# A change to a kernel

A Trainium2 kernel in Tile. Each change is traced through the code before it is run; then its result is given, and at the end why.

## The reference

~~~python
import jax, jax.numpy as jnp
from jax import lax
import numpy as np
D_MODEL = 1024
BATCH = 1
SEQ = 1024
DEPTH = 1
GRID_W = 64
HEAD_DIM = 64
D_MIX = D_MODEL
A_HEADS = 8
A_KV_HEADS = 2
B_HEADS = 8
A_WIDTH = A_HEADS * HEAD_DIM
A_KV_WIDTH = A_KV_HEADS * HEAD_DIM
B_WIDTH = B_HEADS * HEAD_DIM
SPLITS = (A_WIDTH, A_KV_WIDTH, A_KV_WIDTH, A_WIDTH, B_WIDTH, B_WIDTH, B_WIDTH, B_WIDTH)
D_IN = sum(SPLITS)
Q_BLOCK = 128
AXIS_DIM = HEAD_DIM // 2
ROPE_PAIRS = AXIS_DIM // 2
ROPE_THETA = 10000.0
NA_KH = 8
NA_KW = 16
NA_COL_BLOCK = 16
NA_BAND = NA_COL_BLOCK + NA_KW
EPS = 1e-6
kernel_name = "hymba_gqa_axialrope_natten_encoder"
def _rmsnorm(x, gain):
    x32 = x.astype(jnp.float32)
    y = x32 * lax.rsqrt(jnp.mean(x32 * x32, axis=-1, keepdims=True) + EPS)
    return (y * gain.astype(jnp.float32)).astype(x.dtype)
def _axial_rope_tables(seq, dtype):
    t = jnp.arange(seq, dtype=jnp.int32)
    row = (t // GRID_W).astype(jnp.float32)
    col = (t % GRID_W).astype(jnp.float32)
    inv = ROPE_THETA ** (-jnp.arange(ROPE_PAIRS, dtype=jnp.float32) * (2.0 / AXIS_DIM))
    ang_r = row[:, None] * inv[None, :]
    ang_c = col[:, None] * inv[None, :]
    ang = jnp.concatenate([ang_r, ang_r, ang_c, ang_c], axis=-1)
    return jnp.cos(ang)[:, None, :].astype(dtype), jnp.sin(ang)[:, None, :].astype(dtype)
def _rotate_half_axial(x):
    shp = x.shape
    xr = x.reshape(shp[:-1] + (2, 2, ROPE_PAIRS))
    x1 = xr[..., 0, :]
    x2 = xr[..., 1, :]
    return jnp.stack([-x2, x1], axis=-2).reshape(shp)
def _gqa_blocked(q, k, v):
    b, s, h, d = q.shape
    hk = k.shape[2]
    g = h // hk
    nb = s // Q_BLOCK
    qb = q.reshape(b, nb, Q_BLOCK, hk, g, d).transpose(1, 0, 2, 3, 4, 5)
    scale = d ** -0.5
    def block(qi):
        sc = jnp.einsum('bqkgd,bskd->bkgqs', qi, k).astype(jnp.float32) * scale
        p = jax.nn.softmax(sc, axis=-1).astype(v.dtype)
        return jnp.einsum('bkgqs,bskd->bqkgd', p, v)
    o = lax.map(block, qb)
    return o.transpose(1, 0, 2, 3, 4, 5).reshape(b, s, h * d)
def _neighbourhood_attn(q, k, v, rpb):
    b, s, h, d = q.shape
    rows = s // GRID_W
    kh = min(NA_KH, rows)
    n_cb = GRID_W // NA_COL_BLOCK
    qg = q.reshape(b, rows, GRID_W, h, d)
    kg = k.reshape(b, rows, GRID_W, h, d)
    vg = v.reshape(b, rows, GRID_W, h, d)
    c = np.arange(GRID_W)
    col_start = np.clip(c - NA_KW // 2, 0, GRID_W - NA_KW)
    band_start = np.clip(np.arange(n_cb) * NA_COL_BLOCK - NA_KW // 2, 0, GRID_W - NA_BAND)
    band_cols = band_start[:, None] + np.arange(NA_BAND)[None, :]
    qc = c.reshape(n_cb, NA_COL_BLOCK)
    qcs = col_start.reshape(n_cb, NA_COL_BLOCK)
    kc = band_cols[:, None, :]
    col_valid = (kc >= qcs[..., None]) & (kc < qcs[..., None] + NA_KW)
    col_idx = np.clip(kc - qc[..., None] + (NA_KW - 1), 0, 2 * NA_KW - 2)
    rpb_col = rpb[:, :, col_idx]
    mask = jnp.asarray(col_valid[:, :, None, :])
    scale = d ** -0.5
    def row_block(args):
        r, q_row = args
        r0 = jnp.clip(r - kh // 2, 0, rows - kh)
        k_rows = lax.dynamic_slice_in_dim(kg, r0, kh, axis=1)
        v_rows = lax.dynamic_slice_in_dim(vg, r0, kh, axis=1)
        k_band = jnp.take(k_rows, band_cols, axis=2)
        v_band = jnp.take(v_rows, band_cols, axis=2)
        qb = q_row.reshape(b, n_cb, NA_COL_BLOCK, h, d)
        sc = jnp.einsum('bjqhd,bkjchd->bhjqkc', qb, k_band).astype(jnp.float32) * scale
        row_idx = r0 + jnp.arange(kh) - r + (NA_KH - 1)
        bias = rpb_col[:, row_idx].transpose(0, 2, 3, 1, 4)
        sc = jnp.where(mask, sc + bias.astype(jnp.float32), -jnp.inf)
        p = jax.nn.softmax(sc, axis=(-2, -1)).astype(v.dtype)
        o = jnp.einsum('bhjqkc,bkjchd->bjqhd', p, v_band)
        return o.reshape(b, GRID_W, h * d)
    o = lax.map(row_block, (jnp.arange(rows), qg.transpose(1, 0, 2, 3, 4)))
    return o.transpose(1, 0, 2, 3).reshape(b, s, h * d)
def setup_inputs(seed: int = 0) -> dict:
    key = jax.random.key(seed)
    ks = jax.random.split(key, 9)
    x = jax.random.normal(ks[0], (BATCH, SEQ, D_MODEL), jnp.float32)
    norm_gain = 1.0 + 0.02 * jax.random.normal(ks[1], (DEPTH, D_MODEL), jnp.float32)
    w_in = jax.random.normal(ks[2], (DEPTH, D_MODEL, D_IN), jnp.float32) * D_MODEL ** -0.5
    q_norm_a = 1.0 + 0.02 * jax.random.normal(ks[3], (DEPTH, HEAD_DIM), jnp.float32)
    k_norm_a = 1.0 + 0.02 * jax.random.normal(ks[4], (DEPTH, HEAD_DIM), jnp.float32)
    na_rpb = 0.02 * jax.random.normal(ks[5], (DEPTH, B_HEADS, 2 * NA_KH - 1, 2 * NA_KW - 1), jnp.float32)
    w_out = jax.random.normal(ks[6], (DEPTH, D_MIX, D_MODEL), jnp.float32) * D_MIX ** -0.5
    final_norm_gain = 1.0 + 0.02 * jax.random.normal(ks[7], (D_MODEL,), jnp.float32)
    return {"x": x, "norm_gain": norm_gain, "w_in": w_in, "q_norm_a": q_norm_a,
            "k_norm_a": k_norm_a, "na_rpb": na_rpb, "w_out": w_out,
            "final_norm_gain": final_norm_gain}
def reference(x, norm_gain, w_in, q_norm_a, k_norm_a, na_rpb, w_out, final_norm_gain):
    b, s, _ = x.shape
    cos, sin = _axial_rope_tables(s, x.dtype)
    split_at = [int(v) for v in np.cumsum(SPLITS)[:-1]]
    for l in range(DEPTH):
        h = _rmsnorm(x, norm_gain[l])
        proj = h @ w_in[l]
        q_a, k_a, v_a, g_a, q_b, k_b, v_b, g_b = jnp.split(proj, split_at, axis=-1)
        q_a = _rmsnorm(q_a.reshape(b, s, A_HEADS, HEAD_DIM), q_norm_a[l])
        k_a = _rmsnorm(k_a.reshape(b, s, A_KV_HEADS, HEAD_DIM), k_norm_a[l])
        q_a = q_a * cos + _rotate_half_axial(q_a) * sin
        k_a = k_a * cos + _rotate_half_axial(k_a) * sin
        v_a = v_a.reshape(b, s, A_KV_HEADS, HEAD_DIM)
        o_a = _gqa_blocked(q_a, k_a, v_a) * jax.nn.silu(g_a)
        o_b = _neighbourhood_attn(q_b.reshape(b, s, B_HEADS, HEAD_DIM),
                                  k_b.reshape(b, s, B_HEADS, HEAD_DIM),
                                  v_b.reshape(b, s, B_HEADS, HEAD_DIM), na_rpb[l])
        o_b = o_b * jax.nn.silu(g_b)
        mixed = jnp.concatenate([o_a, o_b], axis=-1)
        x = x + mixed @ w_out[l]
    return _rmsnorm(x, final_norm_gain)
_drawn_inputs = setup_inputs
def setup_inputs(seed=0):
    import zlib
    import numpy as np
    out = dict(_drawn_inputs(seed))
    spreads = {}
    factors = {'norm_gain': 8.0,
     'q_norm_a': 8.0,
     'k_norm_a': 8.0,
     'na_rpb': 34.614,
     'final_norm_gain': 8.194}
    for name, (base, spread) in spreads.items():
        noise = np.random.default_rng([zlib.crc32(name.encode()), seed]).standard_normal(out[name].shape)
        drawn = base * np.exp(spread * noise) if base else spread * noise
        out[name] = __import__('jax').numpy.asarray(drawn.astype(out[name].dtype))
    for name, factor in factors.items():
        out[name] = (out[name] * factor).astype(out[name].dtype)
    return out
~~~

## The kernel

This version passes the check below. Parts that the changes do not touch are left out, as marked.

~~~python
from contextlib import ExitStack
import numpy as np
import concourse.bass as bass
import concourse.tile as tile
from concourse import mybir
from concourse._compat import with_exitstack
F32 = mybir.dt.float32
F16 = mybir.dt.float16
BF16 = mybir.dt.bfloat16
AF = mybir.ActivationFunctionType
OP = mybir.AluOpType
AX = mybir.AxisListType
PSUM = bass.MemoryType.PSUM
P = 128
KC = 8
NU = 8
GC = 256
NH = 8
D = 64
NX = 4
BASE_A, BASE_B = (1.8, 2.6, 2.9), (0.8, 0.9, 1.0)
HAND = 6
SKEW_A, SKEW_B = 5, 5
FILL_A = [(4, 5.0), (7, 4.2)]
FILL_A_END = 3.6
CHUNKS_A = 264
FILL_B = []
FILL_B_END = 2.4
MORE = 40
SPLIT_AT = (8, 16, 24, 32, 40, 48, 56)
X2_BEHIND = {0: (0, 1), 1: (2,), 2: (3,), 3: (4,), 4: (5,), 5: (6,), 6: (7,)}
PREP = {2: 4, 3: 0, 4: 2}
NEG = -1.0e38
EPS = 1e-6
LN_P = 14.0 * float(np.log(2.0))
AREA, MIX = 34816, 51328
RING, VB1 = 5, 24576
SLOTS = {"both": (16384, 2048, 4), "qc": (24576, 2048, 2), "stg1": (28672, 2048, 3), "stg": (18432, 2048, 3),
         "t": (0, 1536, 5), "ptb": (7680, 1536, 5), "ob": (15360, 1024, 1), "th": (16384, 16512, 2), "tha": (32896, 2048, 1), "y": (16384, 2048, 1),
         "p32": (AREA + 14464, 1536, 2)}
ORDER = (0, 7, 1, 2, 3, 4, 5, 6)
KVA, QA, QB, KB, VB, GATE, GB = 0, 1, 3, 5, 7, 9, 11
ROW0 = [min(max(r - 4, 0), 8) for r in range(16)]
class Flow:
    def __init__(self):
        self.slot = 0
        self.due = {}
        self.queue = []
        self.credit = 0.0
        self.jobs = []
        self.base = None
        self.budget = {}
        self.left = {}
    def at(self, delay, pos, fn, *a):
        self.due.setdefault((self.slot + delay, pos), []).append((fn, a))
    def job(self, eng, cost, fn, *a, delay=1, late=1, key=None):
        self.jobs.append((late, self.slot + delay, self.number(), eng, cost, fn, a, key))
    def need(self, key, done):
        while not done():
            j = min((j for j in self.jobs if j[7] == key), key=lambda j: j[2])
            self.jobs.remove(j)
            self.left[j[3]] = self.left.get(j[3], 0.0) - j[4]
            j[5](*j[6])
    def number(self):
        self.count = getattr(self, "count", 0) + 1
        return self.count
    def urgent(self):
        for j in sorted((j for j in self.jobs if j[0] == 0), key=lambda j: j[2]):
            self.jobs.remove(j)
            j[5](*j[6])
    def work(self, eng):
        b = self.budget.get(eng)
        self.left[eng] = 1e9 if b is None else min(self.left.get(eng, 0.0), 0.5 * b) + b
        while True:
            due = sorted(j for j in self.jobs if j[3] == eng and j[1] <= self.slot and (j[0] == 0 or j[4] / 2 < self.left[eng]))
            if not due:
                return
            j = due[0]
            self.jobs.remove(j)
            self.left[eng] -= j[4]
            j[5](*j[6])
    def run(self, pos):
        for fn, a in self.due.pop((self.slot, pos), []):
            fn(*a)
    def add(self, *gens):
        self.queue += gens
    def fill(self, n):
        self.credit += n
        while self.credit >= 1.0 and self.queue:
            try:
                next(self.queue[0])
                self.credit -= 1.0
            except StopIteration:
                self.queue.pop(0)
        if not self.queue:
            self.credit = 0.0
# ... lines 97 to 115 left out
def kernel_body(ctx: ExitStack, tc: tile.TileContext, x: bass.AP, w: bass.AP, wo: bass.AP,
# ... lines 117 to 120 left out
    one = ctx.enter_context(tc.tile_pool(name="one", bufs=1))
    wraw = ctx.enter_context(tc.tile_pool(name="wraw", bufs=2))
    whl = ctx.enter_context(tc.tile_pool(name="whl", bufs=2))
    tiny = ctx.enter_context(tc.tile_pool(name="tiny", bufs=8))
    ps_s = ctx.enter_context(tc.tile_pool(name="ps_s", bufs=2, space=PSUM))
    ps_v = ctx.enter_context(tc.tile_pool(name="ps_v", bufs=2, space=PSUM))
    ps_p = ctx.enter_context(tc.tile_pool(name="ps_p", bufs=2, space=PSUM))
# ... lines 128 to 130 left out
    def dap(t, off, ap):
        return bass.AP(tensor=t.tensor, offset=t.offset + off, ap=ap)
    def rows_of(t, u, width, off, n):
        return dap(t, 8 * u * width + off, [[64 * width, 16], [width, 8], [1, n]])
    ar = one.tile([P, 16928], F32, name="ar")
    rq = one.tile([P, 9, 512], F32, name="rq").rearrange("p a b -> p (a b)")
    def carve(store, off, shape, dt):
        n = 4 if dt == F32 else 2
        t = store[:, off // 4:off // 4 + int(np.prod(shape)) * n // 4]
        t = t if n == 4 else t.bitcast(dt)
        if len(shape) == 1:
            return t
        names = "abcdef"[:len(shape)]
        return t.rearrange(f"p ({' '.join(names)}) -> p {' '.join(names)}", **dict(zip(names, shape)))
    def area(off, shape, dt):
        return carve(ar, off + 16384, shape, dt)
    turn = {}
    def slot(kind, shape, dt):
        off, size, n = SLOTS[kind]
        k = turn[kind] = turn.get(kind, -1) + 1
        off += k % n * size
        return area(off, shape[1:], dt) if off < AREA else carve(rq, off - AREA, shape[1:], dt)
    def w4(i, shape, dt, name):
        return carve(ar, i * 4096, shape[1:], dt)
    def r6(i, shape, dt, name):
        if i >= 2:
            return carve(rq, (i - 2) * 6144, shape[1:], dt)
        return one.tile(shape, dt, tag=f"r{i}", name=name)
    def tn(name, n=1, tag="t"):
        return tiny.tile([P, n], F32, tag=tag, name=name)
    raw, wp, late, x2 = {}, {}, {}, {}
    def load_w(g):
        raw[g] = wraw.tile([P, KC, GC], F32, tag="raw", name=f"raw{g}")
        if g in gate:
            pool.tensor_copy(raw[g][:, 0, :1], xr[gate[g]][:, 1:])
        pool.dma_start(raw[g], w[g] if g < 13 else wo[g - 13])
        if g >= 3:
            squares(g, 4)
    xts, gate = [], {}
    ones = area(0, [P], F32)[:1]
    grow = one.tile([P, 1024], F32, tag="gain", name="gain_i")[:1]
    gain = ps_s.tile([P, 1024], F32, tag="s", name="gain_p")
    dve.memset(ones, 1.0)
    mh = one.tile([P, NU], F32, name="mh")
    pool.memset(mh, -0.5)
    qkg = one.tile([P, 4, D], F32, name="qkg")
    def load_x(u):
        xts.append(w4(u % NX, [P, 1024], F32, f"x{u}"))
        (act if u == 0 else sp).dma_start(xts[u], rows_of(x, u, 1024, 0, 1024))
# ... lines 180 to 184 left out
    raw[0] = wraw.tile([P, KC, GC], F32, tag="raw", name="raw0")
# ... lines 186 to 188 left out
    raw[1] = wraw.tile([P, KC, GC], F32, tag="raw", name="raw1")
    def load_w1(*cs):
        for i in cs:
            sp.dma_start(raw[1][:, 2 * i:2 * i + 2], w[1, :, 2 * i:2 * i + 2])
    load_w1(*range(2))
    sm = one.tile([P, 96], F32, name="sm")
    S_, RC, EC = 0, 17, 34
    GX, GXI, GQ, GK, SCA = 51, 52, 53, 54, 55
    SCB, NSB, FB, VF = 56, 58, 60, 62
    G2 = 70
    NSA, SHA = 80, 81
    def col(i, n=1):
        return sm[:, i:i + n]
    def scale_gain():
        dve.tensor_reduce(out=col(GXI), in_=gain, axis=AX.X, op=OP.max, apply_absolute_value=True)
        dve.tensor_scalar(col(GXI), col(GXI), 1e-30, 2.0 ** -10, op0=OP.max, op1=OP.mult)
        dve.reciprocal(col(GX), col(GXI))
    tabs = one.tile([P, 4, NU, D], F32, tag="klo", name="tabs")
    def tables_in():
        sp.dma_start(qkg, dap(qk_gain, 0, [[0, P], [D, 4], [1, D]]))
        for k in range(2):
            sp.dma_start(tabs[:, k], rope[k])
# ... lines 211 to 223 left out
    def scale_tab(k):
        pool.tensor_tensor(tabs[:, k], tabs[:, k % 2], qkg[:, k:k + 1, :].to_broadcast([P, NU, D]), op=OP.mult)
    hT = [one.tile([P, KC, 1024], F16, tag=f"hT{i}", name=f"hT{i}") for i in range(2)]
    xhl, xr = {}, {}
    def x_sq(u, e):
        xhl[u] = carve(ar, MIX + 4096 * (u % 4), [2, 1024], F16)
        xr[u] = tn(f"xs{u}", 2, "xs")
        junk = xhl[u][:, 0].bitcast(BF16)
        if e is act:
            act.activation(junk, xts[u], AF.Square, accum_out=xr[u][:, :1])
        else:
            dve.tensor_tensor_reduce(out=junk, in0=xts[u], in1=xts[u], scale=1.0, scalar=0.0, op0=OP.mult,
                                     op1=OP.add, accum_out=xr[u][:, :1])
    def x_rs(u):
        t = xr[u]
        dve.tensor_scalar(t[:, :1], t[:, :1], 1.0 / 1024, EPS, op0=OP.mult, op1=OP.add)
        pool.tensor_tensor(t[:, 1:], t[:, :1], mh[:, :1], op=OP.pow)
        pool.tensor_tensor(t[:, 1:], t[:, 1:], col(GX), op=OP.mult)
    def x_y(u):
        dve.scalar_tensor_tensor(xts[u], xts[u], xr[u][:, 1:], gain, op0=OP.mult, op1=OP.mult)
        act.activation(xhl[u][:, 0], xts[u], AF.Copy)
        x_t(u, 0)
    def x_lo(u, e):
        e.tensor_tensor(xhl[u][:, 1], xts[u], xhl[u][:, 0], op=OP.subtract)
        x_t(u, 1)
    def x_t(u, i):
        sp.dma_start_transpose(hT[i][:, :, u * P:(u + 1) * P], xhl[u][:, i])
    def proj_tile(name):
        return ps_p.tile([P, 2, GC], F32, tag="pj", name=name)
    spare = [ps_v.tile([P, 512], F32, tag="pv", name=f"pv{i}") for i in range(2)][::-1]
    wss = {}
    def alloc_wp(g):
        if g == 13:
            wp[g] = tuple(t[:, :2048].rearrange("p (k c) -> p k c", c=GC) for t in late["r"])
            return
        if g < 15:
            t = whl.tile([P, 2, KC, GC], F16, tag="whl", name=f"whl{g}")
        else:
            if g == 15:
                late["w"] = one.tile([P, 2, 2, KC, GC], F16, tag="hT0", name="whl15")
            t = late["w"][:, g - 15]
        wp[g] = (t[:, 0], t[:, 1])
    def prep_a(g):
        alloc_wp(g)
        wss[g] = [tn(f"wss{g}", 1, "ws")]
        if g:
            act.activation(wp[g][0].bitcast(BF16), raw[g], AF.Square, accum_out=wss[g][0])
            return
        late["half"] = tn("wssh", 1, "ws")
        act.activation(wp[g][0][:, :4].bitcast(BF16), raw[g][:, :4], AF.Square, accum_out=late["half"])
    QUARTERS = [slice(i, i + 2) for i in range(0, KC, 2)]
    def squares(g, delay):
        wss[g] = [tn(f"wss{g}_{k}", 1, "ws") for k in range(4)]
        def quarter(i):
            o = (carve(ar, 16384 + SLOTS["th"][0] + (0 if "six" in late else (turn.get("th", 0) + 1) % 2) * SLOTS["th"][1], [512], BF16)
                 if "b" in late else va_more)
            act.activation(o.rearrange("p (k c) -> p k c", c=GC), raw[g][:, QUARTERS[i]], AF.Square, accum_out=wss[g][i])
            if i == 3:
                job("act", 0, pend.append, g, delay=2 if "b" in late else 1, late=0, key=("sq", g))
        for i in range(4):
            job("act", 0.75 if g < 13 else 1.0, quarter, i, delay=delay, late=3 if g < 13 else 1.2, key=("sq", g))
    def prep_a2(g):
        dve.tensor_tensor_reduce(out=wp[g][0][:, 4:].bitcast(BF16), in0=raw[g][:, 4:], in1=raw[g][:, 4:], scale=1.0,
                                 scalar=late["half"], op0=OP.mult, op1=OP.add, accum_out=wss[g][0])
    def prep_b(g, pt=None):
        if pt is None:
            pt = spare[-1][:, 264 + g:265 + g]
        top = [a.bitcast(BF16)[:, 1:2] for a in (mh[:, :1], *wss[g])]
        n = len(wss[g])
        for i in range(n):
            pe.matmul(pt, top[0].to_broadcast([P, P]), top[1 + i], start=i == 0, stop=i == n - 1)
        t = wss[g][0]
        dve.tensor_scalar(t, pt, -2.0 ** -27, 1e-30, op0=OP.mult, op1=OP.add)
        pool.tensor_tensor(col(S_ + g), t, mh[:, :1], op=OP.pow)
        scaled.add(g)
    def prep_c(g):
        for i in range(0, KC, KC // 2):
            s = slice(i, i + KC // 2)
            act.activation(wp[g][0][:, s], raw[g][:, s], AF.Copy, scale=col(S_ + g))
    def prep_d(g):
        ready.add(g)
        n = KC if g == 0 else KC // 2
        for i in range(0, KC, n):
            s = slice(i, i + n)
            dve.scalar_tensor_tensor(wp[g][1][:, s], raw[g][:, s], col(S_ + g), wp[g][0][:, s], op0=OP.mult, op1=OP.subtract)
        if g > 1:
            prep_e(g)
    def split(g):
        alloc_wp(g)
        def hi(i):
            q = QUARTERS[i]
            act.activation(wp[g][0][:, q], raw[g][:, q], AF.Copy, scale=col(S_ + g))
            job("dve", 0.72, lo, i, delay=0, late=0.5 if g > 11 else 2, key=g)
        def lo(i):
            q = QUARTERS[i]
            dve.scalar_tensor_tensor(wp[g][1][:, q], raw[g][:, q], col(S_ + g), wp[g][0][:, q], op0=OP.mult, op1=OP.subtract)
            if i < 3:
                return
            ready.add(g)
            prep_e(g)
            if g + 2 < 17:
                at(1, "pre", load_w, g + 2)
            if g > 14:
                t = wraw.tile([P, 2, 1024], F32, tag="raw", name=f"x2{g}")
                for i in range(2):
                    have_x2(ORDER[2 * g - 26 + i], t[:, i])
        for i in range(4):
            job("act", 0.3 if g == 14 else 0.6, hi, i, late=0.5 if g > 11 else 2, key=g)
    ready, scaled = set(), set()
    def prep_e(g):
        dve.reciprocal(col(RC + g), col(S_ + g))
        if g < 13:
            dve.tensor_scalar(col(RC + g), col(RC + g), col(GXI), None, op0=OP.mult)
        if g in (KVA, QA, QA + 1):
            t = col(EC + g)
            dve.reciprocal(t, col(RC + g))
            dve.tensor_tensor(t, t, t, op=OP.mult)
            dve.tensor_scalar(t, t, EPS, None, op0=OP.mult)
        if g >= GATE and g < 13:
            dve.tensor_scalar(col(G2 + g - GATE), col(RC + g), 0.5, None, op0=OP.mult)
        if g == KB + 1:
            fin_scales()
        if GB <= g < 13:
            vfac(g - GB)
    pend = []
    want = set()
    def need_w(g):
        if g not in scaled:
            fl.need(("sq", g), lambda: g in pend or g in scaled)
            fl.urgent()
            sums_now(True)
        fl.need(g, lambda: g in ready)
    def try_split(g):
        if g in want and g in scaled:
            split(g)
    def prep(g):
        if g < 3:
            d = PREP.get(g, 1)
            at(d + 1, "pre", prep_a, g)
            at(d + 2, "mid", pend.append, g)
        else:
            want.add(g)
            try_split(g)
    def sums_now(force=False):
        while pend and (force or "b" not in late and late.get("head", 2) == 2 and (pend[0] < 3 or fl.slot >= late.get("again", 0))):
            g = pend.pop(0)
            late["again"] = fl.slot + 2
            prep_b(g)
            try_split(g)
            if g < 3:
                at(1, "pre", prep_c, g)
                at(1, "post", prep_d, g)
                at(2, "pre", load_w, g + 2)
    def fin_scales():
        for hh in range(2):
            t = col(SCB + hh)
            dve.tensor_tensor(t, col(RC + QB + hh), col(RC + KB + hh), op=OP.mult)
            dve.tensor_scalar(t, t, 2.0 ** 28 / 8, None, op0=OP.mult)
            dve.tensor_scalar(col(NSB + hh), t, -1.0, None, op0=OP.mult)
        dve.reciprocal(col(FB, 2), col(SCB, 2))
    def vfac(hh):
        t = tn(f"vf{hh}", 1, "ws")
        dve.tensor_tensor(t, col(RC + VB + hh), col(G2 + GB - GATE + hh), op=OP.mult)
        dve.tensor_scalar(col(VF + 4 * hh, 4), t.to_broadcast([P, 4]), 2.0 ** 14, None, op0=OP.mult)
    def chunks(ops, n, then=None):
        for i in range(0, len(ops), n):
            for o in ops[i:i + n]:
                pe.matmul(*o[0], **o[1])
            if i + n >= len(ops):
                (then or sums_now)()
            elif 2 * i + 2 * n == len(ops) == 24 and n == 3:
                sums_now()
            yield
    def proj_pair(g, up, lhs, evac):
        need_w(g)
        pt = proj_tile(f"pj{g}_{up}")
        hi, lo = wp[g]
        trips = ((0, hi), (0, lo), (1, hi))
        if (g, up) in ((KVA, 0), (QA, 0)):
            seq = [(k, a, b) for a, b in ((0, hi), (1, hi), (0, lo)) for k in range(KC)]
        else:
            seq = [(k, a, b) for k in range(KC) for a, b in trips]
        for i in range(2):
            ops = [((pt[:, i], lhs(a, k, 2 * up + i), b[:, k]), dict(start=n == 0, stop=n == 23))
                   for n, (k, a, b) in enumerate(seq)]
            yield from chunks(ops, 6, (lambda: evac(pt)) if i else None)
    def from_h(a, k, u):
        return hT[a][:, k, u * P:(u + 1) * P]
    kTa = r6(0, [P, NU, 3, P], F16, "kTa")
    va_all = r6(1, [P, 3072], F16, "va")
    va_more = va_all[:, 2080:2592].bitcast(BF16)
    va = va_all[:, :NU * 2 * (2 * D + 2)].rearrange("p (u h d) -> p u h d", u=NU, h=2)
    v_hi, v_lo = slice(0, D + 1), slice(D + 2, 2 * D + 2)
    pool.memset(va[:, :, :, D:D + 1], 1.0)
    qTa = [carve(rq, 8192 * i, [NU, 4, P], F16) for i in range(2)]
    klo1 = carve(rq, 16384, [NU, P], F16)
    def norm_rope(g, up, src, nh, kq, done):
        n = 2 * nh
        s3 = src.rearrange("p a (h d) -> p a h d", d=D)
        if g == KVA:
            both = slot("both", [P, 2, 2, nh, D], F32)
        else:
            both = (area((20480, 24576)[up % 2], [2, 2, nh, D], F32) if g == QA + 1 else
                    w4(4 + up, [P, 2, 2, nh, D], F32, f"qn{g}_{up}"))
        qn, t2 = both[:, 0], both[:, 1]
        sq = t2
        t = tiny.tile([P, 2, NU], F32, tag="t8", bufs=4, name=f"nt{g}_{up}")
        def a():
            act.activation(qn, s3, AF.Copy)
            act.activation(sq, s3, AF.Square)
        def b():
            dve.tensor_reduce(out=t[:, 0, :n], in_=sq.rearrange("p a h d -> p (a h) d"), axis=AX.X, op=OP.add)
            dve.tensor_scalar(t[:, 0, :n], t[:, 0, :n], 1.0 / D, col(EC + g), op0=OP.mult, op1=OP.add)
            pool.tensor_tensor(t[:, 1, :n], t[:, 0, :n], mh[:, :n], op=OP.pow)
        def c():
            rs = t[:, 1, :n].rearrange("p (a h) -> p a h", a=2)[:, :, :, None].to_broadcast([P, 2, nh, D])
            dve.tensor_tensor(qn, qn, rs, op=OP.mult)
            C = tabs[:, 2 * kq, 2 * up:2 * up + 2, None, :].to_broadcast([P, 2, nh, D])
            Sn = tabs[:, 2 * kq + 1, 2 * up:2 * up + 2, None, :].to_broadcast([P, 2, nh, D])
            for a0, b0 in ((0, 32), (32, 0)):
                pool.tensor_tensor(t2[:, :, :, a0:a0 + 32], qn[:, :, :, b0:b0 + 32], Sn[:, :, :, a0:a0 + 32],
                                   op=OP.mult)
            qc = area(18432, [2, nh, D], F32) if g == QA + 1 else slot("qc", [P, 2, nh, D], F32)
            dve.tensor_tensor(qc, qn, C, op=OP.mult)
            pool.tensor_tensor(qn, qc, t2, op=OP.add)
        at(1, "pre", a)
        at(1, "post" if g == QA + 1 else "mid", b)
        at(2 if g == QA + 1 else 1, "post", c)
        done(qn)
    def qa_gen(hh, up):
        def evac(pt):
            g = QA + hh
            stg = slot("stg1", [P, 2, 4, P], F16)
            a, b = (0, D) if hh == 0 else (D, 0)
            def fin(q):
                d = 3 if hh else 2
                at(d, "pre", lambda: act.activation(stg[:, :, :, a:a + D], q, AF.Copy))
                at(d, "mid", lambda: dve.tensor_tensor(stg[:, :, :, b:b + D], q, stg[:, :, :, a:a + D], op=OP.subtract))
                def tr():
                    sp.dma_start_transpose(qTa[hh][:, 2 * up:2 * up + 2].rearrange("p i h t -> p (i h) t"),
                                           stg.rearrange("p i a b -> p (i a b)"))
                at(d, "post", tr)
            norm_rope(g, up, pt, 4, 0, fin)
        yield from proj_pair(QA + hh, up, from_h, evac)
    def kva_gen(up):
        def evac(pt):
            both = slot("stg1", [P, 8, P], F16)
            stg, stg_l = both[:, :6].rearrange("p (i a) b -> p i a b", a=3), both[:, 6:]
            vs = pt[:, :, P:].rearrange("p a (h d) -> p a h d", d=D)
            at(1, "pre", lambda: act.activation(va[:, 2 * up:2 * up + 2, :, :D], vs, AF.Copy, scale=2.0 ** -14))
            def vlo():
                for i in range(2):
                    dve.scalar_tensor_tensor(va[:, 2 * up + i, :, v_lo], vs[:, i], 2.0 ** -14,
                                             va[:, 2 * up + i, :, :D], op0=OP.mult, op1=OP.subtract)
            at(1, "mid", vlo)
            def fin(k):
                def hi():
                    act.activation(stg[:, :, :2, :D], k, AF.Copy)
                    act.activation(stg[:, :, :2, D:], k, AF.Copy)
                at(2, "pre", hi)
                def lo():
                    for h, to in ((0, stg[:, :, 2]), (1, stg_l)):
                        dve.tensor_tensor(to.rearrange("p i (e d) -> p i e d", d=D),
                                          k[:, :, h, None, :].to_broadcast([P, 2, 2, D]),
                                          stg[:, :, h].rearrange("p i (e d) -> p i e d", d=D), op=OP.subtract)
                at(2, "mid", lo)
                def tr():
                    sp.dma_start_transpose(kTa[:, 2 * up:2 * up + 2].rearrange("p i a t -> p (i a) t"),
                                           both[:, :6].rearrange("p a b -> p (a b)"))
                    sp.dma_start_transpose(klo1[:, 2 * up:2 * up + 2], stg_l.rearrange("p a b -> p (a b)"))
                at(2, "post", tr)
            norm_rope(KVA, up, pt[:, :, :P], 2, 1, fin)
        yield from proj_pair(KVA, up, from_h, evac)
    qTb = [[one.tile([P, 4, 4, P], F16, tag=f"q{i}{R}", name=f"qTb{i}{R}") for R in range(2)] for i in range(2)]
    khh = one.tile([P, NH, 1024], F16, tag="khh", name="khh")
    def qb_gen(hh, up):
        def evac(pt):
            stg = slot("stg", [P, 2, 2, 2, 2, D], F16)
            p4 = pt.rearrange("p a (h e d) -> p a h e d", e=2, d=D)
            def hi():
                for e in range(2):
                    act.activation(stg[:, :, :, e, e, :], p4[:, :, :, e, :], AF.Copy, scale=2.0 ** -14)
            def lo():
                for e in range(2):
                    for i in range(2):
                        dve.scalar_tensor_tensor(stg[:, i, :, e, 1 - e, :], p4[:, i, :, e, :], 2.0 ** -14,
                                                 stg[:, i, :, e, e, :], op0=OP.mult, op1=OP.subtract)
                j = 2 * up % 4
                sp.dma_start_transpose(qTb[hh][up // 2][:, j:j + 2].rearrange("p j h t -> p (j h) t"),
                                       stg.rearrange("p i a b c d -> p (i a b c d)"))
            job("act", 0.8, hi, late=0)
            job("dve", 1.2, lo, late=0)
        yield from proj_pair(QB + hh, up, from_h, evac)
    khs = {}
    def kb_gen(hh, pr, R):
        if "klo" not in late:
            late["klo"] = one.tile([P, 4, 1024], F16, tag="klo", name="klo")
        klo = late["klo"]
        hi, lo = wp[KB + hh]
        pt = proj_tile(f"kb{hh}_{pr}_{R}").rearrange("p a b -> p (a b)")
        ops = []
        for k in range(KC):
            for a, b in ((0, hi), (1, hi), (0, lo)):
                ops.append(((pt, b[:, k, pr * P:(pr + 1) * P], hT[a][:, k, R * 512:(R + 1) * 512]),
                            dict(start=len(ops) == 0, stop=len(ops) == 23)))
        def evac():
            if R == 0:
                khs[0] = slot("stg", [P, 1024], F16)
            kt = khs[0]
            cs = slice(R * 512, (R + 1) * 512)
            pp = 2 * hh + pr
            job("act", 0.6, lambda: act.activation(kt[:, cs], pt, AF.Copy, scale=2.0 ** -14), late=0)
            job("dve", 0.7, lambda: dve.scalar_tensor_tensor(klo[:, pp, cs], pt, 2.0 ** -14, kt[:, cs],
                                                          op0=OP.mult, op1=OP.subtract), late=0)
            if R == 1:
                def cp():
                    for e in range(2):
                        for half in range(2):
                            sp.dma_start(khh[half * D:(half + 1) * D, 2 * pp + e], kt[e * D:(e + 1) * D])
                at(1, "post", cp)
        yield from chunks(ops, 3, evac)
    vb = [carve(rq, 0, [NU, 4, 2 * D + 2], F16), area(VB1, [NU, 4, 2 * D + 2], F16)]
    def vb_gen(hh, up):
        def evac(pt):
            v = vb[hh][:, 2 * up:2 * up + 2]
            pool.memset(v[:, :, :, D:D + 1], 1.0)
            p4 = pt.rearrange("p a (h d) -> p a h d", d=D)
            job("act", 0.6, lambda: act.activation(v[:, :, :, :D], p4, AF.Copy, scale=2.0 ** -14), late=0)
            def lo():
                for i in range(2):
                    dve.scalar_tensor_tensor(v[:, i, :, v_lo], p4[:, i], 2.0 ** -14, v[:, i, :, :D],
                                             op0=OP.mult, op1=OP.subtract)
            job("dve", 0.9, lo, late=0)
        yield from proj_pair(VB + hh, up, from_h, evac)
    mixA, mixB = {}, {}
    def g_gen(g, up, mix, cols, isb):
        def evac(pt):
            th = slot("th" if "b" in late else "tha", [P, 2, GC], F32)
            job("act", 0.7, lambda: act.activation(th, pt, AF.Tanh, scale=col(G2 + g - GATE)), late=0)
            m = mix[up][:, :, cols]
            def mul():
                if isb:
                    dve.scalar_tensor_tensor(m, th, 1.0, pt, op0=OP.add, op1=OP.mult)
                    ready.add((up, cols.start))
                    return
                pool.tensor_scalar(th, th, 1.0, col(G2 + g - GATE), op0=OP.add, op1=OP.mult)
                dve.tensor_tensor(m, m, pt, op=OP.mult)
                pool.tensor_tensor(m, m, th, op=OP.mult)
                ready.add(("a", up, cols.start))
            job("dve", 0.75, mul, late=0)
            if g == 12 and up == 2:
                at(0, "end", alloc_x2)
        yield from proj_pair(g, up, from_h, evac)
    def group(g, gens):
        def first(gen):
            prep(g + 1)
            yield from gen
        return [first(gens[0]) if g < 16 else gens[0], *gens[1:]]
    pv, sums, pts, hls = {}, {}, {}, {}
    def a_qk(i, hh, u, h):
        s = ps_s.tile([P, 1024], F32, tag="s", name=f"s{hh}_{u}_{h}")
        q = qTa[hh][:, u, h]
        for c in range(2):
            pe.matmul(s[:, c * 512:(c + 1) * 512], q, kTa[:, 4 * c:4 * c + 4, hh], start=True, stop=False)
        for c in range(2):
            pe.matmul(s[:, c * 512:(c + 1) * 512], q, klo1[:, 4 * c:4 * c + 4] if hh else kTa[:, 4 * c:4 * c + 4, 2],
                      start=False, stop=True)
        nm = tn(f"nm{hh}_{u}_{h}")
        o = 4096 * (i % RING)
        hl, p32 = carve(ar, o, [2, 1024], F16), carve(ar, o + 2048, [1024], F32)
        dve.tensor_tensor_reduce(out=hl[:, 1].bitcast(BF16), in0=s, in1=col(SHA).to_broadcast([P, 1024]), scale=col(NSA),
                                 scalar=3e38, op0=OP.add, op1=OP.min, accum_out=nm)
        act.activation(p32, s, AF.Exp, bias=nm, scale=col(SCA))
        at(0, "mid", lambda: act.activation(hl[:, 0], p32, AF.Copy))
        hls[hh, u, h] = (hl, p32)
    def a_lo(i, hh, u, h):
        hl, p32 = hls.pop((hh, u, h))
        dve.tensor_tensor(hl[:, 1], p32, hl[:, 0], op=OP.subtract)
        if i % 4 == 3:
            pt = one.tile([P, 16, P], F16, tag="gain", name=f"pt{hh}_{u}_{h}")
        else:
            pt = carve(ar, 4096 * RING + 2048 + 4096 * (i % 4), [16, P], F16)
        sp.dma_start_transpose(pt, hl.rearrange("p a b -> p (a b)"))
        pts[hh, u, h] = pt
    def a_pv(i, hh, u, h):
        if h == 0:
            if hh + u:
                spare[:] = [ps_v.tile([P, 512], F32, tag="pv", name=f"pv{hh}_{u}"), spare[0]]
            pv[hh, u] = spare[0][:, :4 * (D + 1)].rearrange("p (h d) -> p h d", h=4)
        late["head"] = h
        o = pv[hh, u][:, h]
        pt = pts.pop((hh, u, h))
        for kt in range(8):
            pe.matmul(o, pt[:, kt], va[:, kt, hh, v_hi], start=kt == 0, stop=False)
            pe.matmul(o[:, :D], pt[:, kt], va[:, kt, hh, v_lo], start=False, stop=False)
            pe.matmul(o, pt[:, 8 + kt], va[:, kt, hh, v_hi], start=False, stop=kt == 7)
        if h == 3:
            def evac():
                sm4 = tn(f"sum{hh}_{u}", 4, "sum")
                dve.reciprocal(sm4, pv[hh, u][:, :, D])
                dve.tensor_scalar(sm4, sm4, col(RC + KVA), 2.0 ** 14, op0=OP.mult, op1=OP.mult)
                m = mixA[u // 2][:, u % 2, hh * GC:(hh + 1) * GC].rearrange("p (h d) -> p h d", d=D)
                dve.tensor_tensor(m, pv[hh, u][:, :, :D], sm4[:, :, None].to_broadcast([P, 4, D]), op=OP.mult)
            job("dve", 0.85, evac, delay=0, late=0)
    bias = {}
    def load_bias(hh, m):
        b = bias[hh] = carve(rq, 8320, [4, 384], F32) if hh else area(18432, [4, 384], F32)
        sp.dma_start(b, rpb[hh])
        sp.dma_start(m, colmask)
        def make(h):
            dve.scalar_tensor_tensor(b[:, h], b[:, h], col(FB + hh), m, op0=OP.mult, op1=OP.add)
            ready.add(("bias", 0, hh, h))
        return make
    def narrow(h):
        hh, h4i = divmod(h, 4)
        pool.tensor_tensor(bias[hh][:, h4i], bias[hh][:, h4i], late["inner"], op=OP.add)
        ready.remove(("bias", 0, hh, h4i))
        ready.add(("bias", 1, hh, h4i))
    def keys(u):
        a = max(u - 1, 0)
        return a, min(u + 1, NU - 1) - a + 1
    banks = []
    def bank(kind):
        if not banks:
            two = [ps_s.tile([P, 2, 512], F32, tag="s", name=f"sb{i}") for i in range(2)]
            banks.extend(t[:, i] for t in two for i in range(2))
            banks.extend(ps_v.tile([P, 512], F32, tag="pv", name=f"pvb{i}") for i in range(2))
        k = turn[kind] = turn.get(kind, -1) + 1
        return banks[k % 4 if kind == "sb" else 4 + k % 2]
    sbs = {}
    def b_scores(u, hs):
        a, n = keys(u)
        ks = slice(a * P, (a + n) * P)
        q = {h: qTb[h // 4][u // 4][:, u % 4, h % 4] for h in hs}
        for h in hs:
            at_s = bank("sb")
# ... lines 660 to 669 left out
        hh, h4i = divmod(h, 4)
# ... lines 671 to 686 left out
    def b_lo(i, u, h):
        hl, t = hls.pop(("b", u, h))
        dve.tensor_tensor(hl[:, 1], t, hl[:, 0], op=OP.subtract)
        k = i - MORE + 5
        pt = (area(32896, [2 * keys(u)[1], P], F16) if k >= 0 and k % 6 == 5 else
              slot("ptb", [P, 2 * keys(u)[1], P], F16))
        sp.dma_start_transpose(pt, hl.rearrange("p a b -> p (a b)"))
        pts["b", u, h] = pt
    def b_pv(i, u, h):
        hh = h // 4
# ... lines 697 to 708 left out
            def evac():
                if (u // 2, hh * GC) not in ready:
                    job("dve", 0.85, evac, late=0)
                    return
                s4 = tn(f"sumb{u}_{hh}", 4, "sumb")
                dve.reciprocal(s4, pv["b", u, hh][:, :, D])
                dve.tensor_tensor(s4, s4, col(VF + 4 * hh, 4), op=OP.mult)
                ot = slot("ob", [P, 4, D], F32)
                dve.tensor_tensor(ot, pv["b", u, hh][:, :, :D], s4[:, :, None].to_broadcast([P, 4, D]), op=OP.mult)
                m = mixB[u // 2][:, u % 2, hh * GC:(hh + 1) * GC].rearrange("p (h d) -> p h d", d=D)
                pool.tensor_tensor(m, m, ot, op=OP.mult)
                ready.add(("b", u, hh))
            job("dve", 0.85, evac, late=0)
    mT, rws, osp = {}, {}, {}
    def mixed(u):
        return mixA[u // 2][:, u % 2], mixB[u // 2][:, u % 2]
    def os_start(u):
# ... lines 726 to 730 left out
        hl = one.tile([P, 2, 1024], F16, tag=f"q{k % 2}0" if k > 3 else "gain", name=f"mhl{u}")
# ... lines 732 to 734 left out
        def sq():
            act.activation(osp[u][0][:, cs[1]].bitcast(BF16), ms[1], AF.Square, accum_out=t[:, 0:1])
            job("dve", 0.95, scale, delay=0, late=0, key=("os", u))
        def scale():
            dve.tensor_tensor_reduce(out=osp[u][0][:, cs[0]].bitcast(BF16), in0=ms[0], in1=ms[0], scale=1.0, scalar=t[:, 0:1],
                                     op0=OP.mult, op1=OP.add, accum_out=t[:, 1:2])
            dve.tensor_scalar(t[:, 1:2], t[:, 1:2], 2.0 ** -30, 1e-36, op0=OP.mult, op1=OP.add)
            pool.tensor_tensor(t[:, 2:3], t[:, 1:2], mh[:, :1], op=OP.pow)
            for i in range(2):
                job("act", 0.72, hi, i, delay=1 + i, late=0, key=("os", u))
        def hi(i):
            act.activation(osp[u][0][:, cs[i]], ms[i], AF.Copy, scale=t[:, 2:3])
            job("dve", 0.8, lo, i, delay=0, late=0, key=("os", u))
        def lo(i):
            dve.scalar_tensor_tensor(osp[u][1][:, cs[i]], ms[i], t[:, 2:3], osp[u][0][:, cs[i]], op0=OP.mult, op1=OP.subtract)
            if i:
                dve.reciprocal(t[:, 3:4], t[:, 2:3])
                os_c(u)
        job("act", 0.82, sq, delay=1, late=0, key=("os", u))
    def os_c(u):
        mT[u] = [m.bitcast(F16).rearrange("p (a b) -> p a b", b=P) for m in mixed(u)]
        for k in range(2):
            sp.dma_start_transpose(mT[u][k], osp[u][k])
        at(2, "end", turn_x2, u)
    def turn_x2(u):
        for v in X2_BEHIND.get(ORDER.index(u), ()):
            due.add(ORDER[v])
            if ORDER[v] in x2:
                in_turn(load_x2, ORDER[v])
    def have_x2(u, t):
        x2[u] = t
        if u in due:
            in_turn(load_x2, u)
    lane = []
    def in_turn(fn, *a):
        lane.append((fn, a))
        if len(lane) == 1:
            fn(*a)
            at(2, "end", next_load)
    def next_load():
        lane.pop(0)
        if lane:
            lane[0][0](*lane[0][1])
            at(2, "end", next_load)
    def alloc_x2():
        c = one.tile([P, 4, 1024], F32, tag="hT1", name="x2b")
        for k, u in enumerate(ORDER[:4]):
            have_x2(u, c[:, k])
    def load_x2(u):
        if u not in loaded:
            loaded.add(u)
            pool.dma_start(x2[u], rows_of(x, u, 1024, 0, 1024))
# ... lines 787 to 789 left out
        def add():
            for i, (u, g) in enumerate(jobs):
                cs = slice((g - 13) * GC, (g - 12) * GC)
                load_x2(u)
                dve.scalar_tensor_tensor(x2[u][:, cs], pt[:, i], rw[:, i:i + 1], x2[u][:, cs], op0=OP.mult, op1=OP.add)
        def then():
            job("dve", 0.5 * len(jobs), add, late=0)
            for u, h in done:
                job("act", 0.82, fin_a, u, h, delay=2, late=2)
# ... lines 799 to 807 left out
    def fin_a(u, h):
        if h == 0:
            fts[u] = (tn(f"of{u}", 4, "of"), slot("y", [P, 2, 512], BF16))
        t, y = fts[u]
        act.activation(y[:, h], x2[u][:, h * 512:(h + 1) * 512], AF.Square, accum_out=t[:, h:h + 1])
        if h:
            job("dve", 2.0, fin_b, u, delay=0, late=2)
    def fin_b(u):
        t = fts[u][0]
        dve.tensor_tensor(t[:, 2:3], t[:, 0:1], t[:, 1:2], op=OP.add)
        dve.tensor_scalar(t[:, 2:3], t[:, 2:3], 1.0 / 1024, EPS, op0=OP.mult, op1=OP.add)
        pool.tensor_tensor(t[:, 3:], t[:, 2:3], mh[:, :1], op=OP.pow)
        for h in range(2):
            cs = slice(h * 512, (h + 1) * 512)
            dve.scalar_tensor_tensor(x2[u][:, cs], x2[u][:, cs], t[:, 3:], late["gout"][:, cs], op0=OP.mult, op1=OP.mult)
            (act if u == ORDER[-1] and h else sp).dma_start(rows_of(out, u, 1024, h * 512, 512), x2[u][:, cs])
    UP = range(4)
    PAIR = 8.0
# ... lines 826 to 896 left out
    def bias_gen():
        def go():
            make = load_bias(0, carve(rq, 8448, [384], F32))
            for h in range(4):
                job("dve", 0.5, make, h, delay=5, late=2)
        at(8, "pre", go)
        return
        yield
# ... lines 905 to 909 left out
    for up in UP:
        mixA[up] = carve(ar, MIX + 4096 * up, [2, 512], F32)
    def run_units(units, skew, qk, lo, pvf, n, hooks=None, by_hand=0, more=1000):
        m, hand = len(units), ExitStack()
# ... lines 914 to 928 left out
    def rates(head, rest):
        per = [r for n, r in head for _ in range(n)]
        return lambda i: per[i] if i < len(per) else rest
# ... lines 932 to 936 left out
    for up in UP:
        mixB[up] = w4(up, [P, 2, 512], F32, f"mB{up}")
    def ahead(g, gen):
        prep(g)
        yield from gen
# ... lines 942 to 945 left out
    def hooks(i):
        if i == 0:
            late["r"] = [one.tile([P, 3072], F16, tag=f"r{j}", name=f"rest{j}") for j in range(2)]
# ... lines 949 to 957 left out
        if i == 46:
            late["gout"] = one.tile([P, 1024], F32, tag="gain", name="gain_o")
            sp.dma_start(late["gout"], dap(gain_out, 0, [[0, P], [1, 1024]]))
    def outs(g):
        us = ORDER[:2]
        return out_gen([(u, g) for u in us], [(u, (g - 14) // 2) for u in us] if g % 2 == 0 else ())
    def row(u, g):
        return out_gen([(u, g), (u, g + 1)], [(u, (g - 13) // 2)])
    a, b = ORDER[2:4]
    fl.add(ahead(15, outs(13)), ahead(16, outs(14)), row(a, 13), outs(15), row(b, 13), outs(16), row(a, 15), row(b, 15))
    def out_row(u):
        last = ([out_gen([(u, 15), (u, 16)], [(u, 1)])] if u != ORDER[-1] else
                [out_gen([(u, 15)]), out_gen([(u, 16)], [(u, 1)])])
        return out_gen([(u, 13), (u, 14)], [(u, 0)]), *last
    def hooks2(i):
        hooks(i)
        if i == MORE - 2:
            late["six"] = True
        for u, k in zip(ORDER, SPLIT_AT):
            if i - SKEW_B - (i >= MORE) == k:
                at(1, "post", os_start, u)
# ... lines 979 to 996 left out
def _columns():
    perm = np.array([a * 32 + h * 16 + i for h in range(2) for a in range(2) for i in range(16)])
    qa = np.concatenate([h * 64 + perm for h in range(8)])
    ka = 512 + np.concatenate([h * 64 + perm for h in range(2)])
    va = np.arange(640, 768)
    seg = lambda a: np.arange(a, a + 512)
    cols = np.concatenate([ka, va, qa, seg(1280), seg(1792), seg(2304), seg(768), seg(2816)])
    return cols, perm
# ... lines 1005 to 1020 left out
def _spread_bias(rpb):
    dr = np.clip(np.arange(16)[None] - np.arange(16)[:, None] + 7, 0, 14)
    dc = (np.arange(24)[None] - np.arange(8)[:, None] + 7).reshape(8, 3, 8)
    b = rpb[:, dr[:, None, None, :, None], dc[None, :, :, None, :]]
    return b.reshape(2, 4, 128, 384).transpose(0, 2, 1, 3)
# ... lines 1026 to 1038 left out
_INS = ["x", "w", "wo", "gain_in", "gain_out", "qk_gain", "rpb", "rope", "colmask", "headmask"]
_OUTS = [((1, 1024, 1024), "float32")]
def kernel(**inputs):
# ... lines 1042 to 1048 left out
    for name in _INS:
        a = np.ascontiguousarray(laid[name])
        arrays[f"in_{name}_dram"] = a
        args.append(nc.dram_tensor(f"in_{name}_dram", a.shape, _mybir.dt.from_np(a.dtype), kind="ExternalInput").ap())
    for i, (shape, dtype) in enumerate(_OUTS):
        dt = _mybir.dt.from_np(np.dtype(dtype))
        args.append(nc.dram_tensor(f"out_{i}_dram", shape, dt, kind="ExternalOutput").ap())
# ... lines 1056 to 1061 left out
~~~

## The check

Each version is built for the chip and then run in the instruction-level simulator with its race detector on. The run must end, and the outputs must be finite and agree with the reference within bounds. A version can fail by a data race, a semaphore race, a deadlock, NaN or inf, wrong values, a read of memory that it has not written, or a refusal by the build. The simulator fills memory that was never written with NaN and refuses most reads of bytes that still belong to an earlier tile. Tile gives a tile its slot at its first write; tiles of one tag take their slots in the order in which the code first writes them, while other ready work may be reordered; a deadlock over slots is found when the kernel is built.

## Change 1, to the kernel above

~~~diff
--- before.py
+++ after.py
@@ -456,7 +456,7 @@
             stg = slot("stg1", [P, 2, 4, P], F16)
             a, b = (0, D) if hh == 0 else (D, 0)
             def fin(q):
-                d = 3 if hh else 2
+                d = 4 if hh else 2
                 at(d, "pre", lambda: act.activation(stg[:, :, :, a:a + D], q, AF.Copy))
                 at(d, "mid", lambda: dve.tensor_tensor(stg[:, :, :, b:b + D], q, stg[:, :, :, a:a + D], op=OP.subtract))
                 def tr():
~~~

### Trace

1. The single hunk alters `d` in `qa_gen` for hh=1 from 3 to 4. Three callbacks move one slot later for group QA+1 = 2: the ACT copy of `q` into `stg` ("pre"), the DVE subtract into `stg` ("mid") and the transpose into `qTa[1]` ("post"). The buffers touched are `stg1` slots, the `qn` buffer read as `q`, and `qTa[1]`. hh=0 keeps 2. No pool tag, shape, bank or semaphore is altered.

2. Lifetime of `q`. For g == QA+1, `both` is `area((20480, 24576)[up % 2], [2, 2, nh, D])`: 2·2·4·64·4 = 4096 bytes, in two buffers. Pairs up=0 and 2 share 20480; pairs 1 and 3 share 24576. All are views of the one tile `ar`, so Tile orders conflicting accesses as the code emits them. A late read is therefore no race; it simply sees whatever was written last.

3. Callbacks for a pair whose evac runs in slot s: `at(1, "pre", a)` writes qn and sq; b runs at s+1 "post"; c runs at s+2 "post" and ends with `pool.tensor_tensor(qn, qc, t2, op=OP.add)`. The old reads were at s+3 "pre" and "mid"; the new ones are at s+4 "pre" and "mid". c precedes both, so the producer side holds.

4. Does pair up+2 overwrite the buffer first? If its evac is k slots later, its `a` runs at s+k+1 "pre". The old subtract at s+3 "mid" needed k ≥ 3; the new one at s+4 "mid" needs k ≥ 4. So k has to be counted.

5. Pacing. `proj_pair` has two halves of 24 matmuls in chunks of 6, hence 8 yields, with evac at the eighth. One pair per slot would give k=2 and break the earlier version, so QA+1 does not run at that pace. Its special offsets in `area` avoid the phase A rings (p32/hl in 0..20480, pt in 22528..34816, while area(18432) starts at byte 34816), which fits filler work under the A units. `FILL_A = [(4, 5.0), (7, 4.2)]` then gives cumulative credit 5, 10, 15, 20, 24.2, 28.4, 32.6. `run_units` and `step` are partly left out, so the exact start is not visible.

6. With up=0 of QA+1 done in the slot before the first fill at these rates, the evacs of up=1, 2, 3 come at credit 8, 16, 24: slots 1, 3, 4 counted from the first fill. From up=0 to up=2, k = 4; from up=1 to up=3, k = 3. The old reads at slots 2 and 4 preceded the overwrites at 4 and 5. The new reads fall on slots 3 and 5, that of up=1 exactly on the slot of its overwrite.

7. Order within slot 5. `Flow.at` appends to a list and `run` walks it in order. The "pre" list holds the up=1 copy (registered in slot 1) before `a` of up=3 (registered in slot 4). The high half is thus still right. Then `act.activation(qn, s3, AF.Copy)` overwrites qn, and at "mid" the subtract of up=1 reads raw projections of up=3. The pair up=0 and 2, with k = 4, is spared. Pairs 2 and 3 have no successor in these buffers.

8. Size of the wrong low half. `prep_b` forms S = 2^14/‖W‖; with 1024·256 weights an element is near 32. `scale_gain` puts h near 2^10. A sum over 1024 terms is about 2^10·2^5·2^5 = 2^20, which agrees with the 2^-14 scaling that V, QB and KB get before fp16. The normalised q needs none, but raw q near 10^6 minus a small high half exceeds fp16's 65504. `stg` is F16, so the low half becomes ±inf, and the transpose into `qTa[1]` reads it. The Trainium skill does not say how the narrowing treats overflow; a clamp would leave wrong finite scores.

9. Other places. `stg1` has 3 slots; group QA+1 takes turns 8..11, slots 2, 0, 1, 2. up=0 and up=3 share one, written in slots 3 and 8, and the up=0 transpose is emitted in slot 3. That closes. QB's `stg` slot at 20480 is written after credit 40, about slot 9, while the up=2 reads are at slot 7: no clash. `qTa[1]` is first needed by the hh=1 units, far later.

10. Weighing: no race and no slot cycle arises, because the ordering follows emission. The overwrite before the delayed subtract is met under the printed rates; only a slower unseen pacing (k ≥ 4) would spare it. The expected failure is infinity in the fp16 low half and NaN after it, with finite wrong values the second possibility.

Verdict before the run: it produces NaN or inf (chance of passing: 17 in 100).

### Result

The version produced NaN or inf.

~~~text
NonfiniteError: ar_78 has 62047 nonfinite elements, 47.338104248046875%
~~~

## Trying a fix

Step 7 found it: `a` of pair `up+2` refills `qn` before the "mid" subtract. Step 8 leads to the 62047 nonfinite elements in `ar_78`, the tile holding `stg` and the score rings. The repair tried here emits the subtract before that refill.

~~~diff
--- before.py
+++ after.py
@@ -459,5 +459,5 @@
                 d = 4 if hh else 2
                 at(d, "pre", lambda: act.activation(stg[:, :, :, a:a + D], q, AF.Copy))
-                at(d, "mid", lambda: dve.tensor_tensor(stg[:, :, :, b:b + D], q, stg[:, :, :, a:a + D], op=OP.subtract))
+                at(d, "pre" if hh else "mid", lambda: dve.tensor_tensor(stg[:, :, :, b:b + D], q, stg[:, :, :, a:a + D], op=OP.subtract))
                 def tr():
                     sp.dma_start_transpose(qTa[hh][:, 2 * up:2 * up + 2].rearrange("p i h t -> p (i h) t"),
~~~

With pairs of one buffer at least three slots apart, both reads of `q` are registered before `a` of `up+2`, so in a shared "pre" list they come first; Tile then makes the refill wait for them. The delay `d = 4` stays, and hh=0 is unchanged. The remaining risk is a left-out user of the `stg1`, `qn` or `qTa[1]` bytes that the later slot meets; printed `stg` and `stg1` turns leave room, so this weighs little. Chance of passing: 89 in 100.

The patched version passed the check.

The run confirms the patched order: the subtract now reads `q` before the refill. This cures the fault and keeps `d = 4`; only the "mid" place, apart from the copy, is given up. The order still needs pairs of one buffer at least three slots apart, which the forecast takes from partly left-out pacing. The buffer choice `(20480, 24576)[up % 2]` is another place to mend. The patched version was not run on a chip.

## Why change 1 failed

The deciding rule comes from the code: every read of a hand-carved buffer has to be emitted before that buffer's next write. Conflicting uses of `ar` are ordered as emitted, so a read placed too late gets the new data and no race is reported. Before the change, `d = 3` put the subtract at "mid" of the slot before the overwrite. A chip would compute from the wrong data too.

The trace in hindsight. The forecast was right. Steps 6 and 7 decided it: k = 3, and the subtract meets the next pair's raw copy. Step 5 is wrong in one range: p32 is carved at `o + 2048` with 4096 bytes, so the p32/hl ring reaches byte 22528, not 20480; its conclusion stands, since the `area` offsets still lie past it. Step 8's open doubt about fp16 overflow is settled for the simulator: the values became nonfinite rather than clamped. The share below one half agrees with step 7's claim that the high half stays right. The pacing in steps 5 and 6 rested on the partly unprinted `run_units` and `step` and on up=0 of QA+1 being done before the first fill; the failure fits it, and so does the pass of the patched version, whose order needs k of at least 3.

To carry over. When a callback that reads a hand-carved, alternating buffer is delayed, count the slots until the next user's first write, including order within a slot, because emission order then gives the reader the new data without any race report.
